# Two-branch mixing layer with attention, layer norm and a gated feed-forward

A Trainium2 kernel in Tile, and a series of changes to it. Each change is traced through the code, then its result is given.

The kernel computes one layer over 1024 rows of width 1024: two gated branches are projected, merged, multiplied by `w_o` in `mix`, layer-normalised row by row in blocks of 128 rows, and passed through a gated feed-forward with a short convolution. Float32 operands are split into a high and a low F32R part, PE forms three of the four products, and the feed-forward products are arranged as seven block products held in `OPS`. SBUF is a set of single-buffer slots such as B1 or W8; `ring` walks the slot list of a key in `AT`, and `group` tiles such as GL are carved into column slices. The scheduler tracks reads and writes per tile and sets the semaphores, while `tc.issue_after` adds an edge from instructions traced in its block to a given instruction of the same engine. The rows of each block after the first norm are scaled by `store_x1` and kept in the DRAM tile `x1_d`.

## The inputs

The reference program's inputs, by name, type and shape:

~~~text
x: float32 [1, 1024, 1024]
c: float32 [1, 1024]
w_ada: float32 [1, 1024, 6144]
b_ada: float32 [1, 6144]
w_in: float32 [1, 1024, 9232]
b_gate: float32 [1, 2048]
conv_a: float32 [1, 4, 3072]
a_log: float32 [1, 8]
dt_bias: float32 [1, 8]
norm_a: float32 [1, 128]
rel_bias: float32 [1, 16, 320]
w_branch_a: float32 [1, 1024, 1024]
w_branch_b: float32 [1, 1024, 1024]
w_o: float32 [1, 1024, 1024]
ln1_g: float32 [1, 1024]
ln1_b: float32 [1, 1024]
w_up: float32 [1, 1024, 5632]
conv_ffn: float32 [1, 3, 5632]
b_conv_ffn: float32 [1, 5632]
w_down: float32 [1, 2816, 1024]
ln2_g: float32 [1, 1024]
ln2_b: float32 [1, 1024]
~~~

## The kernel

This version passes the check below. Parts that the changes do not touch are left out, as marked.

~~~python
import math
from contextlib import ExitStack, contextmanager, nullcontext
import concourse.bass as bass
import concourse.tile as tile
from concourse import mybir
from concourse.masks import make_identity
from concourse._compat import with_exitstack
F32 = mybir.dt.float32
F32R = mybir.dt.float32r
AF = mybir.ActivationFunctionType
ALU = mybir.AluOpType
AX = mybir.AxisListType
PSUM = bass.MemoryType.PSUM
DRAM = bass.MemoryType.DRAM
P = 128
S = 1024
D = 1024
NK = 8
NT = 8
HA = 8
HB = 16
ALPHA = 2.0 ** 0.25
LN_EPS = 1e-5
RMS_EPS = 1e-6
L2_EPS = 1e-6
NEG = -1e30
PF = 0
PI = 2000
PT = 2000
PC = 2000
NB = {}
X1D = (5,)
TB = 0
X1L = 6
RB = 3
WB = 3
VJ = 5
GE = ()
H0 = 1
LAG0 = 2
PACC = 1
PTR = 0
G0 = 1
GA = (3, 2, 2, 2, 3, 2, 2, 99)
EP = (4,12)
OL = (1,3,5)
EPP = 1
POM = 1
PO = ((1, 5, 2, 3, 7, 6, 4), (1, 5, 2, 3, 7, 6, 4))
ED = ((4,0),(5,0),(5,1),(6,0))
TO = 1
TP = ()
M7 = (7, 6, 4)
T4P = ()
MS = 6
PWM = ()
PWL = 0
LP = (2,14)
TS = (0,1,2)
PL = (0,1,2,3)
XM = (0,2,4,6,7)
XP = (0,2)
GB = (0, 0, 0, 0, 0, 0, 0, 9)
_T, _E0, _E1 = ([f"{n}{i}" for i in range(m)] for n, m in (("T", 4), ("A", 7), ("B", 7)))
def _at(group, step_, n, first=0):
    return tuple((group, first + step_ * i) for i in range(n))
OB = (*_T, *_E0[0::2], *_E1[0:4], *_at("GO", 1024, 4))
MA = (_E1[5], _E1[6], _E0[1], _E0[3], _E0[5], "GT", "SA", "SB")
AT = {
    "wa": (*_E1[0:6], _T[2], _T[3]), "xj": tuple(_E0[2:7]), "h32": (_E1[6], "SA"), "wab": (_E0[0],),
    "acc0": _at("G", 256, 3, 2048), "v0": _at("G", 128, 4, 2816), "rab": _at("G", 0, 1, 3328), "abt": _at("G", 0, 1, 1024),
    "bb": _at("G", 0, 1, 3456), "mc": _at("G", 2, 4, 3472), "work": ("FT",),
    "tri": _at("C", 0, 1), "tt0": _at("C", 0, 1, 256),
    "hbg": _at("C", 0, 1, 512), "beta": _at("C", 0, 1, 528), "gc": _at("C", 0, 1, 592),
    "eg": _at("C", 0, 1, 656), "al": _at("C", 0, 1, 720), "dtb": _at("C", 0, 1, 728),
    "one": _at("C", 0, 1, 736),
    "tmp": tuple(_T), "dT": _at("G", 0, 1), "fa": _at("G", 0, 1, 1024), "dd": _at("G", 512, 2, 2048),
    "xt": _at("G", 256, 2, 3072), "zd": _at("G", 256, 2, 3584),
    "ft": _at("F", 256, 2), "pr": _at("F", 256, 2, 512), "gt": _at("GG", 512, 2),
    "vn": _at("V", 128, 3), "sn": _at("V", 128, 3, 384), "jk": _at("V", 0, 1, 768),
    **{n: (_E0[i], _E1[i]) for i, n in enumerate(("y0", "y1", "am", "at", "kd", "vs", "sz"))},
    "smss": _at("SM", 16, 2), "smtail": _at("SM", 4, 2, 32),
    **{"sm" + n: _at("SM", 8, 2, 40 + 16 * i)
       for i, n in enumerate(("egl", "kss", "rk", "bk", "bkk", "nbe", "eq", "so", "ro"))},
    "v": (*_T, _E1[5], _E1[6]), "qs": (_E0[0], _E0[1], "GT"), "kh": (_E0[2], _E0[3], "SA"),
    "kl": (_E0[4], _E0[5], "SB"), "ob": (_E0[6],), "ph": (_E1[0], _E1[2]), "pl": (_E1[1], _E1[3]), "ph0": ("GT",), "pl0": ("SB",),
    "phx": _at("X", 512, 2), "plx": _at("X", 512, 2, 256),
    "bt": _at("GA", 640, 2), "sb": (*_at("GA", 640, 4, 1280), ("FA", 384)),
    "ot": (("GA", 3840), ("FA", 0)), "mx": _at("FA", 4, 8, 256),
    "gb": _at("GB", 512, 2), "macc": _at("M", 0, 1),
    "st": _at("ST", 12, 2), "mv": _at("ST", 4, 4, 36), "gtb": (MA[0],), "g1b": (_E1[1],),
    "b1b": (_E1[2],), "r": (_E1[3], ("GL", 0)), "x1": _at("GL", 1024, 2, 1024),
    "h2": _at("GL", 0, 1, 3072),
    "t2": ("T0", "T1", "T2", "T3"), "t3": ("A0", "A2", "A4", "A6"), "t4": ("B5", "B6", "A1", "A3"),
    "tf": _at("TF", 512, 2), "t2f": (*_at("TE", 512, 2), *_at("TO", 512, 2)),
    "wop": ("W3", "W4", "W5", "W6", "W7", "W8", "FT", "B4", "SA"), "wr": ("W0", "W1", "W2", "GT"),
    "ws": _at("S", 512, 2), "u": _at("U", 512, 2), "cc": ("B0", ("GL", 1024), "B1"),
    "yy": ("B3", "B2", ("GL", 0)), "c5": _at("GL", 512, 2, 3072), "u2": _at("GL", 512, 2, 2048),
    "dr": ("W0", "W1", "W2", "GT", "A0", "A2", "A4", "A6", "T0", "T1", "T2", "T3", "B5", "B6", "A1", "A3",
           "FT", "B4", "SA", "W3"),
    "dop": ("W4", "W5", "W6", "W7", "W8", *_at("L", 1024, 6)),
    "ds": (*_at("S", 512, 2), *_at("TA", 512, 2), *_at("GD", 512, 8)),
    "uu": (*_at("UA", 512, 2), *_at("UB", 512, 2)), "gfb": ("B2",),
    "lr": ("FT", "B4", "SA", "W3"),
    "lop": (*_at("L", 1024, 2, 6144), "B3", "W0", "W1", "W2", "GT", "A0", "A2", "A4", "A6", "T0", "T1", "T2", "T3",
            "B5"),
    "gb2": ("W4", "W5"), "sq": ("W6", "W7"), "acc": _at("ACC", 1024, 8), "xr": _at("GD", 1024, 4),
}
RINGS = {"d": (0, 1, 2), "c": (3, 4), "m": (5, 6), "i": (7,), "px": (3,), "pm": (4,),
         "qkv": (0, 1), "s": (5, 6, 2), "s0": (2, 5), "pt0": (6,), "pt": (3, 4), "po": (7,),
         "a": (0, 1), "b": (5, 6, 2), "mod": (7,),
         "wo": (0, 1, 3, 4), "t": (5, 6), "X": (2, 7), "Z": (0, 3), "Y": (1, 4), "V": (5, 6),
         "d0": (0, 1, 2, 3), "d1": (4, 5, 6, 7), "dn": (4, 5, 6, 7, 0, 1, 2, 3)}
class Pool:
    def __init__(self, pool, bufs):
        self.pool, self.bufs, self.count = pool, bufs, {}
    def tile(self, shape, dtype, *, tag, name, bufs=None):
        n = bufs or self.bufs
        i = self.count.get(tag, 0)
        self.count[tag] = i + 1
        return self.pool.tile(shape, dtype, tag=f"{tag}_{i % n}", name=name, bufs=1)
@contextmanager
def open_pool(tc, name, bufs=1, **kw):
    with tc.tile_pool(name=name, bufs=1, reuse_waits="tile", **kw) as p:
        yield Pool(p, bufs)
@with_exitstack
def hybrid_layer(
# ... lines 128 to 132 left out
):
    nc = tc.nc
    PE, DVE, ACT, POOL, SP = nc.tensor, nc.vector, nc.scalar, nc.gpsimd, nc.sync
    dbg = dbg or {}
    def pool(name, **kw):
        return open_pool(tc, name, **kw)
    def dump(key, src):
        if key in dbg:
            SP.dma_start(dbg[key], src)
    def f(ap):
        return ap.bitcast(F32)
    def split(h, l, src, he, le):
        if he is ACT:
            ACT.copy(h, src)
        else:
            he.tensor_copy(h, src)
        return le.tensor_tensor(l, src, f(h), ALU.subtract).ins
    def load_split(h, l, src, he, le, a=1):
        raw = W.tile([P, 1024], F32, tag="raw", bufs=RB, name=nm("raw"))
        SP.dma_start(raw.rearrange("p (a b) -> p a b", a=a) if a > 1 else raw, src)
        split(h, l, raw, he, le)
    def kview(w, c0, n):
        return w[:, c0:c0 + n].rearrange("(k p) n -> p k n", p=P)
    x2, out2 = x[0], out[0]
    w_ada2, w_in2 = w_ada[0], w_in[0]
    w_up2, w_down2, w_o2 = w_up[0], w_down[0], w_o[0]
    wbr = (w_branch_a[0], w_branch_b[0])
    cst = ctx.enter_context(pool("cst"))
    scr = ctx.enter_context(pool("scr", space=DRAM))
    oa_d = scr.tile([NK, P, S], F32, tag="oa_d", name="oa_d")
    ob_d = scr.tile([NK, P, S], F32, tag="ob_d", name="ob_d")
    x1_d = scr.tile([NT, P, D], F32, tag="x1_d", name="x1_d")
    rel_d = scr.tile([HB, P, 768], F32, tag="rel_d", name="rel_d")
    mod_d = scr.tile([1, 4 * D], F32, tag="mod_d", name="mod_d")
    gcum_d = scr.tile([HA, S], F32, tag="gcum_d", name="gcum_d")
    qk_d = scr.tile([2 * NK, P, S], F32, tag="qk_d", name="qk_d")
    gates_d = scr.tile([2 * NK, P, S], F32, tag="gates_d", name="gates_d")
    ident = cst.tile([P, P], F32, tag="ident", name="ident")
    make_identity(nc, ident)
    mhalf = cst.tile([P, 2 * NT], F32, tag="mhalf", name="mhalf")
    POOL.memset(mhalf, -0.5)
    ones = cst.tile([P, P], F32, tag="ones", name="ones")
    DVE.memset(ones, 1.0)
    VO = {"c": 0, "b_ada": 8, "b_gate": 56, "b_ffn": 72, "conv_a": 116, "norm": 212,
          "ln1g": 213, "ln1b": 221, "conv_f": 229}
    vt = cst.tile([P, 361], F32, tag="vt", name="vt")
    def col(key, i):
        return vt[:, VO[key] + i:VO[key] + i + 1]
    uid = [0]
    def nm(s):
        uid[0] += 1
        return f"{s}_{uid[0]}"
    W = ctx.enter_context(pool("W"))
    hpool = ctx.enter_context(pool("hT"))
    hh = hpool.tile([P, NK, S], F32R, tag="hh", name="hh")
    hl = hpool.tile([P, NK, S], F32R, tag="hl", name="hl")
    slots = ctx.enter_context(pool("slots"))
    banks = ctx.enter_context(tc.tile_pool(name="ps", bufs=1, reuse_waits="tile", space=PSUM))
    turn, groups = {}, {}
    def group(key, slot, n, dtype=F32):
        if slot in ("hh", "hl"):
            groups[key] = hpool.tile([P, n], dtype, tag=slot, name=nm(slot))
        else:
            groups[key] = place(slot, [P, n], dtype, slot)
    def place(at, shape, dtype, name):
        if isinstance(at, str):
            if at[0] == "W":
                i = int(at[1:])
                return W.pool.tile(shape, dtype, tag=f"{('raw', 'wh', 'wl')[i // 3]}_{i % 3}", name=nm(name), bufs=1)
            return slots.tile(shape, dtype, tag=at, name=nm(name))
        v = groups[at[0]][:, at[1]:at[1] + math.prod(shape[1:])]
        if len(shape) == 3:
            v = v.rearrange("p (a b) -> p a b", a=shape[1])
        elif len(shape) == 4:
            v = v.rearrange("p (a b c) -> p a b c", a=shape[1], b=shape[2])
        return v
    def step(ring, seq):
        i = turn.get(ring, 0)
        turn[ring] = i + 1
        return seq[i % len(seq)]
    def ring(key, shape, dtype=F32):
        return place(step(key, AT[key]), shape, dtype, key)
    def pbank(name, ring_):
        b = step("ps_" + ring_, RINGS[ring_])
        return banks.tile([P, 512], F32, tag=f"b{b}", name=name, bufs=1)
    def mtile(name, tag="m"):
        return pbank(name, tag)
    def dhalf(name):
        return pbank(name, "d")
    def wblock(src, a, he=ACT, le=POOL):
        wh = W.tile([P, 1024], F32R, tag="wh", bufs=WB, name=nm("wh"))
        wl = W.tile([P, 1024], F32R, tag="wl", bufs=WB, name=nm("wl"))
        load_split(wh, wl, src, he, le, a)
        return (wh.rearrange("p (a b) -> p a b", a=a), wl.rearrange("p (a b) -> p a b", a=a))
    def mm_fm(ps, w, rh, rl, n, ks=range(NK)):
        wh, wl = w
        for k in ks:
            for a, r in ((wh, rh), (wh, rl), (wl, rh)):
                PE.matmul(ps, a[:, k, :], r[k][:, 512 * n:512 * n + 512],
                          start=(k == 0 and a is wh and r is rh),
                          stop=(k == NK - 1 and a is wl))
# ... lines 234 to 248 left out
    csil = cst.tile([P, NK], F32, tag="csil", name="csil")
    hbg = ring("hbg", [P, 2 * NK])
    def vectors(o, group, eng=SP):
        v = ring("v0", [P, P])
        r = 0
        for s_ in group:
            n = s_.shape[0]
            eng.dma_start(v[r:r + n, :], s_)
            r += n
        pv = pbank(nm("pv"), "px")
        PE.transpose(pv[:, :r], v[:r, :], ident[:r, :r])
        ACT.copy(vt[:, o:o + r], pv[:, :r])
    def rows(v):
        return v.rearrange("(r p) -> r p", p=P)
# ... lines 263 to 265 left out
    GC = 7 * D + 2 * HA
# ... lines 267 to 279 left out
    def ab_weights():
        raw = ring("rab", [P, NK, 16])
        SP.dma_start(raw, kview(w_in2, 4 * D, 16))
        wab = ring("wab", [P, NK, 32], F32R)
        split(wab[:, :, 0:16], wab[:, :, 16:32], raw, DVE, POOL)
        al = ring("al", [P, HA])
        dtb = ring("dtb", [P, HA])
        SP.dma_start(al, a_log.partition_broadcast(P).rearrange("p o h -> p (o h)"))
        SP.dma_start(dtb, dt_bias.partition_broadcast(P).rearrange("p o h -> p (o h)"))
        ACT.activation(al, al, AF.Exp)
        return wab, al, dtb
# ... lines 291 to 305 left out
    def load_x(j):
        xj = ring("xj", [P, NT, P])
        SP.dma_start(xj, x2[:, j * P:j * P + P].rearrange("(t p) n -> p t n", p=P))
        return xj
    LEAD, LAG = 2, LAG0
    first = {"k": (D, "d", "d"), "g": (GC, "m", "m"), "q": (0, "d", "i")}
    wfirst, pend = {}, {}
    def first_weights(m):
        wfirst[m] = wblock(kview(w_in2, first[m][0], P), NK)
    def dense_chunk(k):
        for m in first:
            if m not in pend:
                pend[m] = [pbank(nm("pfirst"), r) for r in first[m][1:]]
            for n in range(2):
                mm_fm(pend[m][n], wfirst[m], hhk, hlk, n, [k])
# ... lines 321 to 324 left out
    for j in range(NK):
# ... lines 326 to 332 left out
        for n in range(2):
            N = slice(512 * n, 512 * n + 512)
# ... lines 335 to 359 left out
    for n in range(2):
        N = slice(512 * n, 512 * n + 512)
# ... lines 362 to 370 left out
    def t8(name):
        t_ = work[:, 64 * len(used):64 * len(used) + 64]
        used.append(name)
        return t_.rearrange("p (h t) -> p h t", h=HA)
# ... lines 375 to 417 left out
    B = [slice(32 * i, 32 * i + 32) for i in range(4)]
    def big(name):
        return ring(name if name in ("y0", "y1", "am", "at", "kd", "vs", "sz") else "tmp", [P, NT, P])
    def flat(t_):
        return t_.rearrange("p t d -> p (t d)")
    def mbank(name, tag="m"):
        return mtile(nm(name), tag).rearrange("p (t d) -> p t d", t=4)
    def sm(name, n=NT):
        return ring("sm" + name, [P, n])
    def rsq(v, key, n=NT):
        r_ = sm("r" + key, n)
        POOL.tensor_tensor(r_, v, mhalf[:, 0:n], ALU.pow)
        return r_
    def halves(name, col0, ready=None):
        w = None if ready else wblock(kview(w_in2, col0, P), NK)
        for n in range(2):
            ps = ready[n] if ready else dhalf(nm(name))
            if not ready:
                mm_fm(ps, w, hhk, hlk, n)
            yield n, slice(512 * n, 512 * n + 512), ps
# ... lines 438 to 459 left out
    def sumsq(dst, src, junk=None):
        if junk is None:
            junk = ring("jk", [P, P])
        ACT.activation(junk, src, AF.Square, accum_out=dst)
    def stage_k(h):
# ... lines 465 to 510 left out
        fa_d = scr.tile([4, NT, 32, 32], F32, tag="fa_d", bufs=2, name=nm("fa_d"))
        c["ft_d"] = scr.tile([4, NT, 32, 32], F32, tag="ft_d", bufs=2, name=nm("ft_d"))
# ... lines 513 to 523 left out
    def stage_q(h, c):
# ... lines 525 to 529 left out
        for g in range(2):
            G = slice(4 * g, 4 * g + 4)
# ... lines 532 to 576 left out
    def stage_inverse(h, c):
# ... lines 578 to 580 left out
        for g in range(2):
            G = slice(4 * g, 4 * g + 4)
# ... lines 583 to 670 left out
    def qk_block(i):
        for n, N, ps in halves("pqk", Q0 + i * P):
            gt_ = ring("gt", [P, 512])
            ACT.copy(gt_, ps)
            SP.dma_start(qk_d[i][:, N], gt_)
    def late_qk_block(i):
        w = wblock(kview(w_in2, Q0 + i * P, P), NK)
        raw = W.tile([P, S], F32, tag="raw", bufs=RB, name=nm("raw"))
        for n in range(2):
            ps = pbank(nm("pqk"), "qkv")
            mm_fm(ps, w, hhk, hlk, n)
            N = slice(512 * n, 512 * n + 512)
            ACT.copy(raw[:, N], ps)
            SP.dma_start(qk_d[i][:, N], raw[:, N])
    def gate_block(j):
        if isinstance(j, tuple):
            return qk_block(j[0])
        for n, N, ps in halves("pgt", GC + j * P, pend.pop("g", None)):
            gt_ = ring("gt", [P, 512])
            ACT.activation(gt_, ps, AF.Tanh, bias=hbg[:, j:j + 1], scale=0.5)
            SP.dma_start(gates_d[j][:, N], gt_)
    macc = [None]
    def mod_rows(i):
# ... lines 694 to 697 left out
        for k0 in range(4 * (i % 2), 4 * (i % 2) + 4, 2):
            rv = W.tile([P, 2, 512], F32, tag="raw", bufs=RB, name=nm("raw"))
# ... lines 700 to 718 left out
    def some_gates(n):
        for _, j in zip(range(n), gates):
            gate_block(j)
# ... lines 722 to 725 left out
    for h in range(HA):
        ORD = "sigKq"
# ... lines 728 to 754 left out
    def qk_proj(c0, p):
        if (c0 - Q0) // P + p in EP + LP:
            raw = W.tile([P, S], F32, tag="raw", bufs=RB, name=nm("raw"))
# ... lines 758 to 790 left out
    def attention(h, qs_, khh, kll, vt_, ob):
# ... lines 792 to 798 left out
        for ts in ((0, 1), (2, 3), (4,), (5,), (6,), (7,)) if z else ((0, 1), (2, 3), (4, 5), (6, 7)):
# ... lines 800 to 832 left out
            for b0 in range(0, len(blocks), 4):
# ... lines 834 to 839 left out
                B = slice(b0 % 8, b0 % 8 + len(bl))
# ... lines 841 to 857 left out
            ACT.copy(tmp[a0:a0 + 64, :], po[b0:b0 + 64, 0:n])
            DVE.tensor_tensor(ob[a0:a0 + 64, P * t0:P * t0 + n], po[a0:a0 + 64, 0:n],
                              tmp[a0:a0 + 64, :], ALU.add)
    group("GA", "G", 4096)
# ... lines 862 to 864 left out
    for p in range(HB // 2):
# ... lines 866 to 870 left out
        for sl, ps in qk_proj(Q0, p):
            for e in range(2):
                a, b = (0, 64) if e == 0 else (64, 0)
                ACT.activation(qh[e][a:a + 64, sl], ps[a:a + 64, :], AF.Copy, scale=0.125)
                DVE.scalar_tensor_tensor(qh[e][b:b + 64, sl], ps[a:a + 64, :], 0.125,
                                         f(qh[e][a:a + 64, sl]), ALU.mult, ALU.subtract)
        for sl, ps in qk_proj(Q0 + D, p):
            for e in range(2):
                E = slice(64 * e, 64 * e + 64)
                for d_ in (64 * e, 64 - 64 * e):
                    ACT.copy(kh_[e][d_:d_ + 64, sl], ps[E, :])
                    (POOL if p + NK in EP + LP and (EPP == 2 or EPP == 1 and d_ == 64 * e) else DVE).tensor_tensor(
                        kl_[e][d_:d_ + 64, sl], ps[E, :], f(kh_[e][E, sl]), ALU.subtract)
        ob = ring("ob", [P, S])
        for e in range(2):
# ... lines 886 to 896 left out
    group("ST", "ST", 52)
    ma = [place(o, [P, S], F32, "ma") for o in MA]
    obh, obl = ([place(o, [P, S], F32R, "ob") for o in OB[i::2]] for i in range(2))
    oahk = [oah[:, k, :] for k in range(NK)]
    oalk = [oal[:, k, :] for k in range(NK)]
    for k in range(NK):
        load_split(oahk[k], oalk[k], oa_d[k], ACT, POOL if k in OL else DVE)
    def bcast(key, src):
        t_ = ring(key, [P, D])
        SP.dma_start(t_, src.partition_broadcast(P).rearrange("p o n -> p (o n)"))
        return t_
    wo = []
    for br in range(2):
        if br == 1:
            mh, ml = (t_.rearrange("p k s -> p (k s)").rearrange("p (t k q) -> p t k q", t=NT, k=NK)
                      for t_ in (hh, hl))
        rh, rl = ((oahk, oalk), (obh, obl))[br]
        for j in range(NK):
            w = wblock(kview(wbr[br], j * P, P), NK)
            for n in range(2):
                N = slice(512 * n, 512 * n + 512)
                ps = pbank(nm("pbr"), "ab"[br])
                for k in range(NK):
                    for a, r in ((w[0], rh), (w[0], rl), (w[1], rh)):
                        PE.matmul(ps, a[:, k, :], r[k][:, N],
                                  start=(k == 0 and a is w[0] and r is rh),
                                  stop=(k == NK - 1 and a is w[1]))
                gt_ = ma[j][:, N] if br == 0 else ring("gb", [P, 512])
                SP.dma_start(gt_, gates_d[br * NK + j][:, N])
                if br == 0:
                    DVE.scalar_tensor_tensor(gt_, gt_, 1.0, ps, ALU.add, ALU.mult)
                else:
                    DVE.scalar_tensor_tensor(gt_, gt_, 1.0, ps, ALU.add, ALU.mult)
                    POOL.tensor_tensor(gt_, gt_, ma[j][:, N], ALU.add)
                    T4 = slice(4 * n, 4 * n + 4)
                    split(mh[:, T4, j, :], ml[:, T4, j, :],
                          gt_.rearrange("p (t q) -> p t q", t=4), ACT, DVE)
                    if "merged" in dbg:
                        SP.dma_start(dbg["merged"][j * P:j * P + P, N], gt_)
            if br == 0:
                for k in {5: (0, 1), 6: (2, 3, 4), 7: (5, 6, 7)}.get(j, ()):
                    load_split(obh[k], obl[k], ob_d[k], ACT, DVE)
            if br == 1 and j == 0:
                gtb = bcast("gtb", mod_d[:, 0:D])
                DVE.tensor_scalar(gtb, gtb, 0.5, None, ALU.mult)
            if br == 1 and j and (j % 2 == 0 or j == NK - 1):
                for k in ([j // 2 - 1] if j < NK - 1 else range(3, NK)):
                    a, b = (place(o, [P, D], F32R, "wo") for o in (*MA[1:], *OB[:9])[2 * k:2 * k + 2])
                    raw = W.tile([P, D], F32, tag="raw", bufs=RB, name=nm("raw"))
                    SP.dma_start(raw, w_o2[k * P:k * P + P, :])
                    DVE.tensor_tensor(raw, raw, gtb, ALU.mult)
                    split(a, b, raw, ACT, DVE)
                    wo.append((a, b))
    mark = {}
    def stats(halves):
        st_ = ring("st", [P, 2, 6])
        for i, v in enumerate(halves):
            DVE.bn_stats(st_[:, i, :], v)
        mv = ring("mv", [P, 4])
        DVE.bn_aggr(mv[:, 0:2], st_)
        mark["stats"] = DVE.tensor_scalar(mv[:, 2:3], mv[:, 1:2], LN_EPS, None, ALU.add).ins
        mark["pow"] = POOL.tensor_tensor(mv[:, 2:3], mv[:, 2:3], mhalf[:, 0:1], ALU.pow).ins
        return mv
    def norm(r, n_out, cuts):
        mv = stats([r[:, 0:512], r[:, 512:1024]])
        mark["norm"] = DVE.scalar_tensor_tensor(mv[:, 3:4], mv[:, 0:1], -1.0, mv[:, 2:3],
                                                ALU.mult, ALU.mult).ins
        for N in cuts:
            ACT.activation(n_out[:, N], r[:, N], AF.Identity, bias=mv[:, 3:4], scale=mv[:, 2:3])
    group("GL", "G", 4096)
    g1b = bcast("g1b", ln1_g)
    b1b = bcast("b1b", ln1_b)
    for v in (g1b, b1b):
        DVE.tensor_scalar(v, v, ALPHA, None, ALU.mult)
    def mix(t):
        ps = [pbank(nm("pwo"), "wo") for _ in range(2)]
        for n_, k in [(n, k) for n in ((0,), (1,)) for k in range(NK)] if t >= MS else [((0, 1), k) for k in range(NK)]:
            for a, b in ((mh, 0), (mh, 1), (ml, 0)):
                for n in n_:
                    PE.matmul(ps[n], a[:, t, k, :], wo[k][b][:, 512 * n:512 * n + 512],
                              start=(k == 0 and a is mh and b == 0),
                              stop=(k == NK - 1 and a is ml))
        return ps
    ps, nxt = mix(0), mix(1)
    mrow = ring("macc", [P, P])[0:16, :]
    SP.dma_start(mrow, mod_d[:, D:3 * D].rearrange("o (r p) -> (o r) p", p=P))
    pmr = pbank("pmr", "t")
    PE.transpose(pmr[:, 0:16], mrow, ident[0:16, 0:16])
    aff = cst.tile([P, 24], F32, tag="aff", name="aff")
    g1f, b1f, s1 = aff[:, 0:8], aff[:, 8:16], aff[:, 16:24]
    g1c, b1c = vt[:, VO["ln1g"]:VO["ln1g"] + 8], vt[:, VO["ln1b"]:VO["ln1b"] + 8]
    DVE.tensor_scalar(s1, pmr[:, 8:16], 1.0, None, ALU.add)
    DVE.tensor_tensor(g1f, s1, g1c, ALU.mult)
    DVE.tensor_tensor(b1f, s1, b1c, ALU.mult)
    DVE.tensor_tensor(b1f, pmr[:, 0:8], b1f, ALU.add)
    late, t2f = [], []
    group("TE", "FT", 1024)
    group("TO", "B4", 1024)
    for t in range(NT):
        if 0 < t < NT - 1:
            nxt = mix(t + 1)
        r = ring("r", [P, D])
        SP.dma_start(r, x2[t * P:t * P + P, :])
        m_ = ring("x1", [P, D]) if t < X1L else r
        for n in range(2):
            N = slice(512 * n, 512 * n + 512)
            DVE.scalar_tensor_tensor(r[:, N], r[:, N], ALPHA, ps[n], ALU.mult, ALU.add)
        norm(r, r, [slice(0, 512), slice(512, 1024)] if t >= MS else [slice(0, 1024)])
        def store_x1(t=t, r=r, m_=m_):
            (DVE if t >= X1L else POOL).tensor_tensor(m_, r, g1b, ALU.mult)
            (DVE if t in X1D or t >= X1L else POOL).tensor_tensor(m_, m_, b1b, ALU.add)
            SP.dma_start(x1_d[t], m_)
        if t < NT - 1 and t < X1L:
            store_x1()
        h32 = ring("h2", [P, NK, P])
        if t == NT - 1:
            b11 = place("W8", [P, 4, P], F32, "b11")
            for q in range(4):
                DVE.scalar_tensor_tensor(b11[:, q], f(mh[:, 3, q]), b1f[:, q:q + 1], f(ml[:, 3, q]),
                                         ALU.subtract, ALU.add)
        for g in range(2):
            G4 = slice(4 * g, 4 * g + 4)
            pn = pbank(nm("pn"), "t")
            for k in range(4):
                tr = PE.transpose(pn[:, k * P:k * P + P], r[:, (4 * g + k) * P:(4 * g + k + 1) * P], ident)
            for k in range(4):
                q = 4 * g + k
                if t == NT - 1 and g == 0:
                    DVE.scalar_tensor_tensor(h32[:, q, :], pn[:, k * P:k * P + P], g1f[:, q:q + 1], b11[:, q],
                                             ALU.mult, ALU.subtract)
                else:
                    ACT.activation(h32[:, q, :], pn[:, k * P:k * P + P], AF.Identity,
                                   bias=b1f[:, q:q + 1], scale=g1f[:, q:q + 1])
            if 4 <= t < NT - 1 and g == 0:
                for part in (mh, ml):
                    DVE.tensor_tensor(h32[:, G4], h32[:, G4], f(part[:, t - 4, G4]), ALU.subtract)
            if t == NT - 1:
                last = split(mh[:, t, G4], ml[:, t, G4], h32[:, G4], ACT, DVE)
        if t < NT - 1:
            split(mh[:, t], ml[:, t], h32, ACT, DVE)
            if t >= X1L:
                store_x1()
        else:
            late.append(store_x1)
        if t >= 4:
            t2f.append(ring("t2f", [P, 4, P]))
            (DVE if t % 2 or t == 6 else POOL).tensor_tensor(t2f[-1], h32[:, 4:8], h32[:, 0:4], ALU.subtract)
        ps = nxt
    OPS = {1: ("A11", "B11"), 2: ("A12", "B21"), 3: ("S4", "B22"), 4: ("A22", "T4"),
           5: ("S1", "T1"), 6: ("S2", "T2"), 7: ("S3", "T3")}
    ADD, SUB = ALU.add, ALU.subtract
    NP = 22
    g_d = scr.tile([NP, P, S], F32, tag="g_d", name="g_d")
    hb = {}
    for n, T, k0 in (("B11", 0, 0), ("B21", 0, 4), ("T1", 4, 0), ("B22", 4, 4)):
        hb[n] = [[a[:, T:T + 4, k0 + k, :] for k in range(4)] for a in (mh, ml)]
    group("TF", "SA", 1024)
    tu = {}
    for n in ("T2", "T3", "T4"):
        tu[n] = [[ring(n.lower(), [P, 2, 512], F32R) for _ in range(2)] for _ in range(2)]
        hb[n] = [[tu[n][v][k // 2][:, k % 2, :] for k in range(4)] for v in range(2)]
    BLOCKS = ((0, 0), (0, 1), (2, 0), (2, 1)) if TO == 0 else ((0, 0), (2, 0), (0, 1), (2, 1))
    def part(v, T, k0, t0, a):
        return f((mh, ml)[v][:, T + t0:T + t0 + 2, k0 + 2 * a:k0 + 2 * a + 2, :]).rearrange(
            "p t k q -> p k t q")
    def put(n, src, t0, a):
        h, l = (tu[n][v][a].rearrange("p k (t q) -> p k t q", q=P)[:, :, t0:t0 + 2] for v in range(2))
        split(h, l, src, ACT, POOL if n in TP else DVE)
    def build(what, t0, a):
        t2 = groups["TO" if t0 else "TE"].rearrange("p (t k q) -> p t k q", t=2, k=4)[
            :, :, 2 * a:2 * a + 2].rearrange("p t k q -> p k t q")
        if what == "T2":
            put("T2", t2, t0, a)
        elif what == "T3":
            t3 = ring("tf", [P, 2, 2, P])
            DVE.tensor_tensor(t3, t2, part(0, 0, 0, t0, a), SUB)
            DVE.tensor_tensor(t3, t3, part(1, 0, 0, t0, a), SUB)
            put("T3", t3, t0, a)
        else:
            e = POOL if t0 + a in T4P else DVE
            e.tensor_tensor(t2, part(0, 0, 4, t0, a), t2, SUB)
            e.tensor_tensor(t2, t2, part(1, 0, 4, t0, a), ADD)
            put("T4", t2, t0, a)
    if TO == 0:
        todo = [(w, *b_) for b_ in BLOCKS for w in ("T2", "T3", "T4")]
    elif TO == 1:
        todo = [(w, *b_) for w in ("T3", "T2", "T4") for b_ in BLOCKS]
    else:
        todo = [(w, *b_) for w in ("T2", "T3", "T4") for b_ in BLOCKS]
    for i, (w, t0, a) in enumerate(todo):
        with tc.issue_after(last if t0 else mark["stats"]):
            build(w, t0, a)
        if i == 5:
            with tc.issue_after(last):
                late[0]()
    group("S", "A5", 1024)
    group("U", "SB", 1024)
    class Up:
        def __init__(self, p):
            self.p, self.done, self.ps = p, {}, {}
            self.g, self.v = (ring("wr", [P, NK, P]) for _ in range(2))
            for t_, m in ((self.g, 0), (self.v, 1)):
                SP.dma_start(t_, kview(w_up2, (m * NP + p) * P, P))
            self.s = None
        def sums(self, two):
            if self.s is None:
                self.s = ring("ws", [P, 4, P])
                DVE.tensor_tensor(self.s, self.v[:, 0:4], self.v[:, 4:8], ADD)
                self.two = False
            if two and not self.two:
                DVE.tensor_tensor(self.s, self.s, self.g[:, 0:4], SUB)
                self.two = True
            return self.s
        def operand(self, n):
# ... lines 1111 to 1127 left out
            o = ring("wop", [P, 2, 4, P], F32R)
            split(o[:, 0], o[:, 1], src, ACT, DVE)
            return o
        def product(self, m):
            bank = {1: "X", 2: "X", 5: "Z", 3: "Z", 7: "V", 4: "V", 6: "Y"}[m]
            new = bank not in self.ps
            if new:
                self.ps[bank] = pbank(nm("pup"), bank)
            ps = self.ps[bank]
            a, b = self.operand(OPS[m][0]), hb[OPS[m][1]]
            for k in range(4):
                for u, v in ((0, 0), (0, 1), (1, 0)):
                    PE.matmul(ps, a[:, u, k, :], b[v][k], start=(new and k == 0 and u == 0 and v == 0),
                              stop=(k == 3 and u == 1), skip_group_check=not new)
            if not hasattr(self, "c"):
                self.c = [None, None]
            getattr(self, f"after{m}")(ps)
        def row(self, m):
            if self.c[m] is None:
                self.c[m] = ring("cc", [P, S])
            return self.c[m]
        def after1(self, ps):
            self.u = ring("u", [P, 512])
            ACT.copy(self.u, ps)
            self.total()
        def after6(self, ps):
            self.y = ps
            self.total()
        def total(self):
            if hasattr(self, "u") and hasattr(self, "y"):
                self.t = ring("u2", [P, 512])
                DVE.tensor_tensor(self.t, self.y, self.u, ADD)
                for fn in self.done.values():
                    fn()
        def later(self, key, fn):
            if hasattr(self, "t"):
                fn()
            else:
                self.done[key] = fn
        def after5(self, ps):
            self.c5 = ring("c5", [P, 512])
            ACT.copy(self.c5, ps)
        def after7(self, ps):
            o = self.row(1)[:, 512:]
            DVE.tensor_tensor(o, ps, self.c5, ADD)
            self.later(7, lambda: POOL.tensor_tensor(o, o, self.t, ADD))
        def after2(self, ps):
            ACT.copy(self.row(0)[:, 0:512], ps)
        def after3(self, ps):
            self.later(3, lambda: DVE.tensor_tensor(self.row(0)[:, 512:], ps, self.t, ADD))
        def after4(self, ps):
            self.later(4, lambda: DVE.tensor_tensor(self.row(1)[:, 0:512], ps, self.t, ADD))
        def finish(self):
            ys = []
            for m in range(2):
                ti, cc = m * NP + self.p, self.c[m]
                y = ring("yy", [P, S])
                ACT.activation(y, cc, AF.Identity, bias=col("b_ffn", ti), scale=col("conv_f", 2 * 44 + ti))
                for tap in (1, 0):
                    d = 2 - tap
                    DVE.scalar_tensor_tensor(y[:, d:], cc[:, :S - d], col("conv_f", tap * 44 + ti), y[:, d:],
                                             ALU.mult, ALU.add)
                if m == 0:
                    ACT.activation(y, y, AF.Silu)
                ys.append(y)
            DVE.tensor_tensor(ys[1], ys[1], ys[0], ALU.mult)
            SP.dma_start(g_d[self.p], ys[1])
            if "g" in dbg:
                SP.dma_start(dbg["g"][self.p * P:self.p * P + P, :], ys[1])
    ups = [Up(0), Up(1)]
    for m in (1, 2, 5, 3):
        for u in ups:
            with tc.issue_after(tr.ins) if m == 2 and u is ups[1] else nullcontext():
                with tc.issue_after(mark["stats"]) if m > 2 else nullcontext():
                    u.product(m)
    for u in ups:
        for m in M7:
            u.product(m)
        u.finish()
    for p in range(2, NP):
        u = Up(p)
        for m in (1, 5, 7, 6, 2, 3, 4) if p < NP - 1 else (5, 1, 7, 6, 4, 2, 3):
            u.product(m)
        u.finish()
    group("GD", "G", 4096)
    group("L", "hl", 8192, F32R)
    group("TA", "SB", 1024)
    group("ACC", "hh", 8192)
    group("UA", "B0", 1024)
    group("UB", "B1", 1024)
    group("S", "A5", 1024)
    gfb = bcast("gfb", mod_d[:, 3 * D:4 * D])
    acc = [ring("acc", [P, D]) for _ in range(NT)]
    uu = [ring("uu", [P, 512]) for _ in range(4)]
    lo_, hi_ = slice(0, 512), slice(512, 1024)
    def load_g(p, to="dr"):
        t_ = ring(to, [P, S])
        SP.dma_start(t_, g_d[p])
        return t_
    def load_w(p, to="dr"):
        t_ = ring(to, [P, D])
        SP.dma_start(t_, w_down2[p * P:p * P + P, :])
        return t_
    class Down:
        def __init__(self, q):
            self.q, self.one, self.two, self.seen = q, {}, {}, set()
        def load(self, i):
            if i == 0:
                self.ga, self.wa = load_g(2 * self.q), load_w(2 * self.q)
            else:
                self.gb, self.wb = load_g(2 * self.q + 1), load_w(2 * self.q + 1)
        def sums(self, side, two):
            if side not in self.one:
                o = self.one[side] = ring("ds", [P, 512])
                if side == "S":
                    DVE.tensor_tensor(o, self.ga[:, hi_], self.gb[:, hi_], ADD)
                else:
                    DVE.tensor_tensor(o, self.wa[:, hi_], self.wa[:, lo_], SUB)
            o = self.one[side]
            if two and side not in self.two:
                t_ = self.two[side] = o if side + "1" in self.seen else ring("ds", [P, 512])
                if side == "S":
                    DVE.tensor_tensor(t_, o, self.ga[:, lo_], SUB)
                else:
                    DVE.tensor_tensor(t_, self.wb[:, hi_], o, SUB)
            return self.two[side] if two else o
        def operand(self, n):
# ... lines 1255 to 1260 left out
            else:
                two = self.sums(n[0], True)
                src, other = {"S4": (gb[:, lo_], two), "S3": (ga[:, lo_], ga[:, hi_]),
                              "T4": (wb[:, lo_], two), "T3": (wb[:, hi_], wa[:, hi_])}[n]
                DVE.tensor_tensor(src, src, other, SUB)
            self.seen.add(n)
            o = ring("dop", [P, 2, 512], F32R)
            split(o[:, 0], o[:, 1], src, ACT, DVE)
            return o
    phases = [5, 4]
# ... lines 1271 to 1326 left out
    for t in range(NT):
        T = slice(t * P, t * P + P)
        a_ = acc[t]
        for n in range(2):
            N = slice(512 * n, 512 * n + 512)
# ... lines 1332 to 1343 left out
        if t < NT - 1:
# ... lines 1345 to 1350 left out
            for n in range(2):
                N = slice(512 * n, 512 * n + 512)
# ... lines 1353 to 1356 left out
        else:
            mv = stats([a_[:, 0:512], a_[:, 512:1024]])
            for n in range(2):
                N = slice(512 * n, 512 * n + 512)
# ... lines 1361 to 1365 left out
def prep(inputs):
    import numpy as np
    r = dict(inputs)
    r["rel_bias"] = np.ascontiguousarray(
        np.pad(np.asarray(inputs["rel_bias"])[:, :, ::-1], ((0, 0), (0, 0), (383, 64)), mode="edge"))
    return r
_INS = ['x', 'c', 'w_ada', 'b_ada', 'w_in', 'b_gate', 'conv_a', 'a_log', 'dt_bias', 'norm_a',
        'rel_bias', 'w_branch_a', 'w_branch_b', 'w_o', 'ln1_g', 'ln1_b', 'w_up', 'conv_ffn',
        'b_conv_ffn', 'w_down', 'ln2_g', 'ln2_b']
_OUTS = [((1, 1024, 1024), 'float32')]
def kernel(**inputs):
# ... lines 1377 to 1384 left out
    for name in _INS:
        a = _np.ascontiguousarray(inputs[name])
        arrays[f"in_{name}_dram"] = a
        args.append(nc.dram_tensor(f"in_{name}_dram", a.shape, _mybir.dt.from_np(a.dtype), kind="ExternalInput").ap())
    for i, (shape, dtype) in enumerate(_OUTS):
        dt = _mybir.dt.from_np(_np.dtype(dtype))
        args.append(nc.dram_tensor(f"out_{i}_dram", shape, dt, kind="ExternalOutput").ap())
# ... lines 1392 to 1397 left out
~~~

## The check

Each version is built for the chip and then run in the instruction-level simulator with its race detector on. The run must end, and the outputs must be finite and agree with the reference within bounds. A version can fail by a data race (a PSUM bank conflict among them), a semaphore race, a deadlock, NaN or inf, wrong values, a read of memory that it has not written, or a refusal by the build. The simulator fills memory that was never written with NaN and refuses most reads of bytes that still belong to an earlier tile. Tile gives a tile its slot at its first write; tiles of one tag take their slots in the order in which the code first writes them, while other ready work may be reordered; a deadlock over slots is found when the kernel is built.

## Change 1, to the kernel above

~~~diff
--- before.py
+++ after.py
@@ -94,8 +94,8 @@
     "t2": ("T0", "T1", "T2", "T3"), "t3": ("A0", "A2", "A4", "A6"), "t4": ("B5", "B6", "A1", "A3"),
     "tf": _at("TF", 512, 2), "t2f": (*_at("TE", 512, 2), *_at("TO", 512, 2)),
     "wop": ("W3", "W4", "W5", "W6", "W7", "W8", "FT", "B4", "SA"), "wr": ("W0", "W1", "W2", "GT"),
-    "ws": _at("S", 512, 2), "u": _at("U", 512, 2), "cc": ("B0", ("GL", 1024), "B1"),
-    "yy": ("B3", "B2", ("GL", 0)), "c5": _at("GL", 512, 2, 3072), "u2": _at("GL", 512, 2, 2048),
+    "ws": _at("S", 512, 2), "u": _at("U", 512, 2), "cc": ("B0", "B1", "B2"),
+    "yy": (("GL", 1024), "B3", ("GL", 0)), "c5": _at("GL", 512, 2, 3072), "u2": _at("GL", 512, 2, 2048),
     "dr": ("W0", "W1", "W2", "GT", "A0", "A2", "A4", "A6", "T0", "T1", "T2", "T3", "B5", "B6", "A1", "A3",
            "FT", "B4", "SA", "W3"),
     "dop": ("W4", "W5", "W6", "W7", "W8", *_at("L", 1024, 6)),
~~~

The change gives the `cc` ring the slots B0, B1 and B2, and the `yy` ring the GL slice at 1024, B3 and the GL slice at 0. Two things are to be checked: whether `g1b` and `b1b` are released from B1 and B2 without waiting on the new `cc` tiles, and whether the `yy` slices of GL overlap no live `x1`, `r`, `u2` or `c5` data.

`g1b` sits in B1 and `b1b` in B2. Their last reader is `store_x1` for t = 7, called as `late[0]()` at `i == 5` and queued on DVE behind `last`; it reads `r`, `g1b` and `b1b` and nothing made by `Up`. Counting calls of `row`, `cc` tile 0 (`ups[0]`, `after2`) takes B0, tile 1 (`ups[1]`, `after2`) B1 and tile 2 (`ups[0]`, `after7`) B2. All three are traced after `late[0]()`, so B1 and B2 are released by work that needs no `cc` tile.

In GL, `u2` holds columns 2048 to 3071 and `c5` 3072 to 4095, disjoint from the `yy` slices at 0 and 1024. The `x1` slice at 1024 last served t = 4, and `r` of t = 7 is the slice at 0. Their last reads are traced before the first `finish`, and GL is one tracked tile, so the `yy` writes wait for them. B3 last held `r` of t = 6, stored inside the row loop, also before `yy` tile 1.

Verdict: it passes the check.

Result: the version passed the check.

## Change 2, to the kernel above

~~~diff
--- before.py
+++ after.py
@@ -1022,8 +1022,8 @@
             for k in range(4):
                 q = 4 * g + k
                 if t == NT - 1 and g == 0:
-                    DVE.scalar_tensor_tensor(h32[:, q, :], pn[:, k * P:k * P + P], g1f[:, q:q + 1], b11[:, q],
-                                             ALU.mult, ALU.subtract)
+                    mark["t1"] = DVE.scalar_tensor_tensor(
+                        h32[:, q, :], pn[:, k * P:k * P + P], g1f[:, q:q + 1], b11[:, q], ALU.mult, ALU.subtract).ins
                 else:
                     ACT.activation(h32[:, q, :], pn[:, k * P:k * P + P], AF.Identity,
                                    bias=b1f[:, q:q + 1], scale=g1f[:, q:q + 1])
@@ -1084,7 +1084,7 @@
     else:
         todo = [(w, *b_) for w in ("T2", "T3", "T4") for b_ in BLOCKS]
     for i, (w, t0, a) in enumerate(todo):
-        with tc.issue_after(last if t0 else mark["stats"]):
+        with tc.issue_after(last if t0 else mark["t1" if w == "T4" else "stats"]):
             build(w, t0, a)
         if i == 5:
             with tc.issue_after(last):
@@ -1198,7 +1198,7 @@
     for m in (1, 2, 5, 3):
         for u in ups:
             with tc.issue_after(tr.ins) if m == 2 and u is ups[1] else nullcontext():
-                with tc.issue_after(mark["stats"]) if m > 2 else nullcontext():
+                with tc.issue_after(mark["stats" if m == 5 else "t1"]) if m > 2 else nullcontext():
                     u.product(m)
     for u in ups:
         for m in M7:
~~~

The change records a DVE instruction of the last row block as `mark["t1"]` and queues the first T4 builds and the opening products of `m == 3` behind it. Two things are to be checked: whether that instruction needs nothing from the DVE work queued behind it, and whether `wop` tiles, W8 included, can still be first written in code order after `b11`.

`mark["t1"]` ends as the k = 3 instruction of t = 7, g = 0. It reads `pn`, written by PE from the normalised `r`, with `g1f` and `b11[:, 3]`, and it writes `h32`. All producers of these, and the earlier readers of `h32`, are traced before it. The T4 builds with `t0 == 0` and the products of `m == 3` are traced after it; in the printed lines their DVE instructions write TE, the `t4` tiles, `ws` and `wop`, none of which it reads. Every new edge points backward in the code, so DVE can issue `t1` first.

`b11` is placed in W8 and read only by the four DVE instructions ending in `t1`. `wop` lists W3 to W8, FT, B4, SA. The products take them in order: `m == 1` W3 and W4, `m == 2` W5 and W6, `m == 5` W7 and W8, `m == 3` FT and B4. W8 is released by `t1`, traced earlier. FT and B4 wait for the T4 builds that read TE and TO; those stand behind `t1` or `last`, neither of which needs a `wop` tile.

Verdict: it passes the check.

Result: the version passed the check.

## Change 3, on top of change 2

~~~diff
--- before.py
+++ after.py
@@ -936,17 +936,16 @@
             if br == 0:
                 for k in {5: (0, 1), 6: (2, 3, 4), 7: (5, 6, 7)}.get(j, ()):
                     load_split(obh[k], obl[k], ob_d[k], ACT, DVE)
-            if br == 1 and j == 0:
-                gtb = bcast("gtb", mod_d[:, 0:D])
-                DVE.tensor_scalar(gtb, gtb, 0.5, None, ALU.mult)
-            if br == 1 and j and (j % 2 == 0 or j == NK - 1):
-                for k in ([j // 2 - 1] if j < NK - 1 else range(3, NK)):
-                    a, b = (place(o, [P, D], F32R, "wo") for o in (*MA[1:], *OB[:9])[2 * k:2 * k + 2])
-                    raw = W.tile([P, D], F32, tag="raw", bufs=RB, name=nm("raw"))
-                    SP.dma_start(raw, w_o2[k * P:k * P + P, :])
-                    DVE.tensor_tensor(raw, raw, gtb, ALU.mult)
-                    split(a, b, raw, ACT, DVE)
+            if br == 1 and (j % 2 == 1 or j == NK - 1):
+                for k in ([j // 2] if j < NK - 1 else range(3, NK)):
+                    at_ = MA[2 * k:2 * k + 2] if k < 4 else OB[2 * k - 8:2 * k - 6]
+                    a, b = (place(o, [P, D], F32R, "wo") for o in at_)
+                    load_split(a, b, w_o2[k * P:k * P + P, :], ACT, DVE)
                     wo.append((a, b))
+    def bcast(key, src):
+        t_ = ring(key, [P, D])
+        SP.dma_start(t_, src.partition_broadcast(P).rearrange("p o n -> p (o n)"))
+        return t_
     mark = {}
     def stats(halves):
         st_ = ring("st", [P, 2, 6])
~~~

The change loads `w_o2` straight into the `wo` pairs with `load_split`, drops the `gtb` tile and its multiply, and places the pairs in `MA` and the first eight `OB` slots. Two things are to be checked: whether each `ma` and `ob` tile has had its last read before a `wo` tile takes its slot, and whether `ps` from `mix` still carries the factor of 0.5 times `mod_d[:, 0:D]`.

In branch 1, `POOL.tensor_tensor(gt_, gt_, ma[j][:, N], ALU.add)` is the last read of `ma[j]`. At j = 1, 3 and 5 the pairs k = 0, 1 and 2 take `MA[0:2]`, `MA[2:4]` and `MA[4:6]`, whose j values are all finished. At j = 7, k = 3 takes `MA[6:8]` and k = 4 to 7 take `OB[0:8]`, after the last branch matmuls that read `obh` and `obl`. Each slot's last read precedes its `wo` tile, so this place holds.

In the version it starts from, `raw` was multiplied column by column by `gtb`, which was 0.5 times `mod_d[:, 0:D]`. Now `load_split` splits `w_o2` as loaded. The gates are stored as tanh and used as `gt_` plus 1.0, twice a sigmoid, so the 0.5 was needed too. No printed line between there and `mix` applies either factor.

`ps` is then added unscaled to `ALPHA` times x in `r`. The layer norm cannot cancel a missing per-column factor on one addend, so all eight row blocks carry wrong values.

Verdict: it gives wrong values.

Result: the version gave wrong values.

~~~text
output 0 (1, 1024, 1024): relative error 1.224e+00 (under 2e-2 is asked for); farthest at (0, 269, 840): 3.8485281467437744 for -7.501291751861572
~~~

## Change 4, on top of change 1

~~~diff
--- before.py
+++ after.py
@@ -1003,11 +1003,13 @@
             DVE.scalar_tensor_tensor(r[:, N], r[:, N], ALPHA, ps[n], ALU.mult, ALU.add)
         norm(r, r, [slice(0, 512), slice(512, 1024)] if t >= MS else [slice(0, 1024)])
         def store_x1(t=t, r=r, m_=m_):
-            (DVE if t >= X1L else POOL).tensor_tensor(m_, r, g1b, ALU.mult)
-            (DVE if t in X1D or t >= X1L else POOL).tensor_tensor(m_, m_, b1b, ALU.add)
+            POOL.tensor_tensor(m_, r, g1b, ALU.mult)
+            (DVE if t in X1D else POOL).tensor_tensor(m_, m_, b1b, ALU.add)
             SP.dma_start(x1_d[t], m_)
-        if t < NT - 1 and t < X1L:
+        if t < X1L:
             store_x1()
+        else:
+            late.append(store_x1)
         h32 = ring("h2", [P, NK, P])
         if t == NT - 1:
             b11 = place("W8", [P, 4, P], F32, "b11")
@@ -1034,10 +1036,6 @@
                 last = split(mh[:, t, G4], ml[:, t, G4], h32[:, G4], ACT, DVE)
         if t < NT - 1:
             split(mh[:, t], ml[:, t], h32, ACT, DVE)
-            if t >= X1L:
-                store_x1()
-        else:
-            late.append(store_x1)
         if t >= 4:
             t2f.append(ring("t2f", [P, 4, P]))
             (DVE if t % 2 or t == 6 else POOL).tensor_tensor(t2f[-1], h32[:, 4:8], h32[:, 0:4], ALU.subtract)
@@ -1170,7 +1168,9 @@
         def after7(self, ps):
             o = self.row(1)[:, 512:]
             DVE.tensor_tensor(o, ps, self.c5, ADD)
-            self.later(7, lambda: POOL.tensor_tensor(o, o, self.t, ADD))
+            def add():
+                self.c21 = POOL.tensor_tensor(o, o, self.t, ADD).ins
+            self.later(7, add)
         def after2(self, ps):
             ACT.copy(self.row(0)[:, 0:512], ps)
         def after3(self, ps):
@@ -1198,12 +1198,16 @@
     for m in (1, 2, 5, 3):
         for u in ups:
             with tc.issue_after(tr.ins) if m == 2 and u is ups[1] else nullcontext():
-                with tc.issue_after(mark["stats"]) if m > 2 else nullcontext():
+                with tc.issue_after(mark["norm"]) if m > 2 else nullcontext():
                     u.product(m)
     for u in ups:
         for m in M7:
             u.product(m)
         u.finish()
+        for fn in late:
+            with tc.issue_after(u.c21):
+                fn()
+        late = []
     for p in range(2, NP):
         u = Up(p)
         for m in (1, 5, 7, 6, 2, 3, 4) if p < NP - 1 else (5, 1, 7, 6, 4, 2, 3):
~~~

The change puts `store_x1` for `t >= X1L` in `late`, runs that list behind `u.c21` after the first `u.finish()`, and moves the early products behind `mark["norm"]`. Two things are to be checked: whether `cc` and `yy` tiles can take B1, B2 and B3 while `store_x1` reads `g1b`, `b1b` and `r`, and whether `late[0]()` and the new loop together run each `store_x1` once.

`late` holds `store_x1` for t = 6 and 7; both of its operations now run on POOL. Inside `for u in ups:` they are traced behind `ups[0].c21`, itself a POOL instruction, so each gets an edge to it. They are the last readers of `g1b` in B1 and `b1b` in B2, one slot each.

With the version it starts from, `cc` tile 0 takes B0, tile 1 (`ups[1]`, `after2`) B1 and tile 2 (`ups[0]`, `after7`) B2. The first write of tile 2 is `DVE.tensor_tensor(o, ps, self.c5, ADD)`, which waits for B2. B2 is freed when `store_x1` has read `b1b`; `store_x1` waits for `c21`; `c21` adds to that same `o` and waits for its first write. The circle is closed. Tile 1 waits on `g1b` in B1 behind the same stores, and `yy` tile 1 on `r` of t = 6 in B3.

At the other place, `late[0]()` already issues t = 6 and the loop issues it again, scaling those rows twice. The build stops on the slots before any value exists.

Verdict: it deadlocks.

Result: the version deadlocked.

~~~text
DeadlockException: Deadlock detected!
Tile dr_2157_17353 (needed by I-17354, InstDMACopy from kernel.py::1233) is waiting for a slot of tag 'T1_0' of pool 'slots' (bufs=1); all of that tag's slots are held by t2_1782_14257.
Tile dr_2153_17345 (needed by I-17346, InstDMACopy from kernel.py::1233) is waiting for a slot of tag 'A2_0' of pool 'slots' (bufs=1); all of that tag's slots are held by t3_1786_14261.
Tile dr_2155_17349 (needed by I-17350, InstDMACopy from kernel.py::1233) is waiting for a slot of tag 'A6_0' of pool 'slots' (bufs=1); all of that tag's slots are held by t3_1788_14263.
Tile cc_1806_14387 (needed by I-14388, InstTensorCopy from kernel.py::1175) is waiting for a slot of tag 'B1_0' of pool 'slots' (bufs=1); all of that tag's slots are held by g1b_1739_13557.
[cut]
~~~

## Change 5, to the kernel above

~~~diff
--- before.py
+++ after.py
@@ -1003,11 +1003,13 @@
             DVE.scalar_tensor_tensor(r[:, N], r[:, N], ALPHA, ps[n], ALU.mult, ALU.add)
         norm(r, r, [slice(0, 512), slice(512, 1024)] if t >= MS else [slice(0, 1024)])
         def store_x1(t=t, r=r, m_=m_):
-            (DVE if t >= X1L else POOL).tensor_tensor(m_, r, g1b, ALU.mult)
-            (DVE if t in X1D or t >= X1L else POOL).tensor_tensor(m_, m_, b1b, ALU.add)
+            POOL.tensor_tensor(m_, r, g1b, ALU.mult)
+            (DVE if t in X1D else POOL).tensor_tensor(m_, m_, b1b, ALU.add)
             SP.dma_start(x1_d[t], m_)
-        if t < NT - 1 and t < X1L:
+        if t < X1L:
             store_x1()
+        else:
+            late.append(store_x1)
         h32 = ring("h2", [P, NK, P])
         if t == NT - 1:
             b11 = place("W8", [P, 4, P], F32, "b11")
@@ -1034,10 +1036,6 @@
                 last = split(mh[:, t, G4], ml[:, t, G4], h32[:, G4], ACT, DVE)
         if t < NT - 1:
             split(mh[:, t], ml[:, t], h32, ACT, DVE)
-            if t >= X1L:
-                store_x1()
-        else:
-            late.append(store_x1)
         if t >= 4:
             t2f.append(ring("t2f", [P, 4, P]))
             (DVE if t % 2 or t == 6 else POOL).tensor_tensor(t2f[-1], h32[:, 4:8], h32[:, 0:4], ALU.subtract)
@@ -1084,11 +1082,8 @@
     else:
         todo = [(w, *b_) for w in ("T2", "T3", "T4") for b_ in BLOCKS]
     for i, (w, t0, a) in enumerate(todo):
-        with tc.issue_after(last if t0 else mark["stats"]):
+        with tc.issue_after(last if t0 else mark["norm"]):
             build(w, t0, a)
-        if i == 5:
-            with tc.issue_after(last):
-                late[0]()
     group("S", "A5", 1024)
     group("U", "SB", 1024)
     class Up:
@@ -1170,7 +1165,9 @@
         def after7(self, ps):
             o = self.row(1)[:, 512:]
             DVE.tensor_tensor(o, ps, self.c5, ADD)
-            self.later(7, lambda: POOL.tensor_tensor(o, o, self.t, ADD))
+            def add():
+                self.c21 = POOL.tensor_tensor(o, o, self.t, ADD).ins
+            self.later(7, add)
         def after2(self, ps):
             ACT.copy(self.row(0)[:, 0:512], ps)
         def after3(self, ps):
@@ -1198,12 +1195,16 @@
     for m in (1, 2, 5, 3):
         for u in ups:
             with tc.issue_after(tr.ins) if m == 2 and u is ups[1] else nullcontext():
-                with tc.issue_after(mark["stats"]) if m > 2 else nullcontext():
+                with tc.issue_after(mark["norm"]) if m > 2 else nullcontext():
                     u.product(m)
     for u in ups:
         for m in M7:
             u.product(m)
         u.finish()
+        for fn in late:
+            with tc.issue_after(u.c21):
+                fn()
+        late = []
     for p in range(2, NP):
         u = Up(p)
         for m in (1, 5, 7, 6, 2, 3, 4) if p < NP - 1 else (5, 1, 7, 6, 4, 2, 3):
~~~

The change defers `store_x1` for `t >= X1L` to a loop behind `u.c21` after the first `u.finish()`, and replaces `mark["stats"]` with `mark["norm"]`. Two things are to be checked: whether `add` has set `u.c21` when that loop reads it, and whether the `cc` and `yy` tiles in B1, B2 and B3 can get their slots without waiting on the deferred reads of `g1b`, `b1b` and `r`.

`M7 = (7, 6, 4)`, so `ups[0]` runs `after7` before `after6`. At `after7` there is no `self.t`, and `later` stores `add` under key 7. `self.u` was set in `after1`, so `after6` lets `total` make `self.t` and call every stored function. `add` has set `c21` before `u.finish()`, and the loop can read it.

The loop issues `store_x1` for t = 6 and 7 once each, both operations on POOL, with edges behind `c21`, also on POOL. These are the last readers of `g1b` in B1, `b1b` in B2 and, for t = 6, `r` in B3.

`cc` lists B0, the GL slice, B1: tile 2 is `row(1)` of `ups[0]` and needs the single slot of B1. Its first write, `DVE.tensor_tensor(o, ps, self.c5, ADD)`, waits for `g1b` to be released; that waits for the stores; the stores wait for `c21`; and `c21` reads the `o` which that first write produces. No member can start. `yy` tiles 0 and 1 in B3 and B2 wait behind the same stores, so the build finds a deadlock.

Verdict: it deadlocks.

Result: the version deadlocked.

~~~text
DeadlockException: Deadlock detected!
Tile dr_2157_17350 (needed by I-17351, InstDMACopy from kernel.py::1230) is waiting for a slot of tag 'T1_0' of pool 'slots' (bufs=1); all of that tag's slots are held by t2_1782_14257.
Tile dr_2159_17354 (needed by I-17355, InstDMACopy from kernel.py::1230) is waiting for a slot of tag 'T3_0' of pool 'slots' (bufs=1); all of that tag's slots are held by t2_1784_14259.
Tile dr_2153_17342 (needed by I-17343, InstDMACopy from kernel.py::1230) is waiting for a slot of tag 'A2_0' of pool 'slots' (bufs=1); all of that tag's slots are held by t3_1786_14261.
Tile dr_2155_17346 (needed by I-17347, InstDMACopy from kernel.py::1230) is waiting for a slot of tag 'A6_0' of pool 'slots' (bufs=1); all of that tag's slots are held by t3_1788_14263.
[cut]
~~~
